# A change to a kernel

A Trainium2 kernel in Tile. Each change is traced through the code before it is run; then its result is given, and at the end why.

## The inputs

From the reference program:

~~~python
D_MODEL = 1024
BATCH = 1
SEQ = 1024
DEPTH = 1
MLA_HEADS = 8
MLA_Q_LORA = 384
MLA_KV_LORA = 256
MLA_NOPE = 64
MLA_ROPE = 32
MLA_V = 64
MLA_W = MLA_HEADS * MLA_V
ROPE_THETA = 10000.0
Q_BLOCK = 128
MLSTM_HEADS = 4
MLSTM_DH = 128
MLSTM_W = MLSTM_HEADS * MLSTM_DH
MLSTM_CHUNK = 64
CONV_WIDTH = 5
D_FF = 4 * D_MODEL
NORM_EPS = 1e-6
IN_SPLITS = (MLA_Q_LORA, MLA_KV_LORA, MLA_ROPE, MLSTM_W, MLSTM_W, MLSTM_W, MLSTM_W, 4 * MLSTM_HEADS, D_MODEL, D_MODEL)
IN_COLS = MLA_Q_LORA + MLA_KV_LORA + MLA_ROPE + 4 * MLSTM_W + 4 * MLSTM_HEADS + 2 * D_MODEL
kernel_name = "hybrid_mla_mlstm_gated_block"
_drawn_inputs = setup_inputs
def setup_inputs(seed: int = 0) -> dict:
    key = jax.random.key(seed)
    ks = jax.random.split(key, 24)
    def nrm(k, shape, fan_in):
        return jax.random.normal(k, shape, jnp.float32) * (fan_in ** -0.5)
    def gain(k, shape):
        return 1.0 + 0.02 * jax.random.normal(k, shape, jnp.float32)
    x = jax.random.normal(ks[0], (BATCH, SEQ, D_MODEL), jnp.float32)
    offset = jax.random.randint(ks[1], (BATCH, 1), 0, 1024, dtype=jnp.int32)
    positions = jnp.arange(SEQ, dtype=jnp.int32)[None, :] + offset
    fgate_base = jnp.linspace(3.0, 6.0, MLSTM_HEADS, dtype=jnp.float32)
    return {
        "x": x,
        "positions": positions,
        "norm_mix_g": gain(ks[2], (DEPTH, D_MODEL)),
        "w_in": nrm(ks[3], (DEPTH, D_MODEL, IN_COLS), D_MODEL),
        "mla_q_norm_g": gain(ks[4], (DEPTH, MLA_Q_LORA)),
        "mla_w_uq": nrm(ks[5], (DEPTH, MLA_Q_LORA, MLA_HEADS * (MLA_NOPE + MLA_ROPE)), MLA_Q_LORA),
        "mla_kv_norm_g": gain(ks[6], (DEPTH, MLA_KV_LORA)),
        "mla_w_ukv": nrm(ks[7], (DEPTH, MLA_KV_LORA, MLA_HEADS * (MLA_NOPE + MLA_V)), MLA_KV_LORA),
        "mlstm_conv_w": nrm(ks[8], (DEPTH, CONV_WIDTH, 1, 2 * MLSTM_W), CONV_WIDTH),
        "mlstm_conv_b": 0.02 * jax.random.normal(ks[9], (DEPTH, 2 * MLSTM_W), jnp.float32),
        "mlstm_igate_b": 0.1 * jax.random.normal(ks[10], (DEPTH, 2, MLSTM_HEADS), jnp.float32),
        "mlstm_fgate_b": fgate_base + 0.1 * jax.random.normal(ks[11], (DEPTH, 2, MLSTM_HEADS), jnp.float32),
        "mlstm_out_norm_g": gain(ks[12], (DEPTH, MLSTM_W)),
        "w_branch_mla": nrm(ks[13], (DEPTH, MLA_W, D_MODEL), MLA_W),
        "w_branch_mlstm": nrm(ks[14], (DEPTH, MLSTM_W, D_MODEL), MLSTM_W),
        "w_out": nrm(ks[15], (DEPTH, D_MODEL, D_MODEL), D_MODEL),
        "norm_mlp_g": gain(ks[16], (DEPTH, D_MODEL)),
        "w_mlp_up": nrm(ks[17], (DEPTH, D_MODEL, D_FF), D_MODEL),
        "w_mlp_down": nrm(ks[18], (DEPTH, D_FF, D_MODEL), D_FF),
        "norm_final_g": gain(ks[19], (D_MODEL,)),
    }
def setup_inputs(seed=0):
    import zlib
    import numpy as np
    out = dict(_drawn_inputs(seed))
    spreads = {}
    factors = {'norm_mix_g': 5.039,
     'mla_q_norm_g': 8.0,
     'mla_kv_norm_g': 8.0,
     'mlstm_conv_b': 64.0,
     'mlstm_igate_b': 64.0,
     'mlstm_out_norm_g': 37.321,
     'norm_mlp_g': 8.96,
     'norm_final_g': 8.171}
    for name, (base, spread) in spreads.items():
        noise = np.random.default_rng([zlib.crc32(name.encode()), seed]).standard_normal(out[name].shape)
        drawn = base * np.exp(spread * noise) if base else spread * noise
        out[name] = __import__('jax').numpy.asarray(drawn.astype(out[name].dtype))
    for name, factor in factors.items():
        out[name] = (out[name] * factor).astype(out[name].dtype)
    return out
~~~

## The kernel

This version passes the check below. Parts that the changes do not touch are left out, as marked.

~~~python
import math
from contextlib import ExitStack
import numpy as np
import concourse.bass as bass
import concourse.tile as tile
from concourse import mybir
from concourse.masks import make_identity
from concourse._compat import with_exitstack
F32 = mybir.dt.float32
F32R = mybir.dt.float32r
I32 = mybir.dt.int32
AF = mybir.ActivationFunctionType
ALU = mybir.AluOpType
AX = mybir.AxisListType
PSUM = bass.MemoryType.PSUM
P = 128
S = 1024
D = 1024
NT = S // P
KT = D // P
EPS = 1e-6
QL, KVL, ROPE, NOPE, VD = 384, 256, 32, 64, 64
MH = 8
LH, DH = 4, 128
DFF = 4096
IN_COLS = 4784
OFF_CQ, OFF_CKV, OFF_MQ, OFF_MK, OFF_MV, OFF_MO, OFF_MG, OFF_GA, OFF_GB = (
    0, 384, 672, 1184, 1696, 2208, 2720, 2736, 3760)
SCALE = (NOPE + ROPE) ** -0.5
CSC = 0.25 * DH ** -0.5
NEG = -1.0e30
VW = DH + 2
@with_exitstack
def kernel_body(ctx: ExitStack, tc: tile.TileContext, x, positions, norm_mix_g, w_in, mla_q_norm_g,
# ... lines 35 to 39 left out
    const = ctx.enter_context(tc.tile_pool(name="const", bufs=1))
    sm = ctx.enter_context(tc.tile_pool(name="small", bufs=4))
    sl = ctx.enter_context(tc.tile_pool(name="slots", bufs=NSLOT))
    wp = ctx.enter_context(tc.tile_pool(name="wp", bufs=NWR))
    dr = ctx.enter_context(tc.tile_pool(name="dr", bufs=16, space=bass.MemoryType.DRAM))
    psa = ctx.enter_context(tc.tile_pool(name="psa", bufs=2, space=PSUM))
    psb = ctx.enter_context(tc.tile_pool(name="psb", bufs=4, space=PSUM))
# ... lines 47 to 51 left out
    def slot(shape, dt=F32, p="s"):
        return sl.tile(shape, dt, tag="s", name=nm(p))
    def small(shape, dt=F32, tag="m", bufs=4):
        return sm.tile(shape, dt, tag=tag, name=nm("m"), bufs=bufs)
    def bankA(p="a"):
        return psa.tile([P, 1024], F32, tag="A", name=nm(p))
    def bankB(p="b"):
        return psb.tile([P, 512], F32, tag="B", name=nm(p))
    def dump(name, ap, dst):
        if name in dbg:
            nc.sync.dma_start(out=dst(dbg[name]), in_=ap)
    def split(h, l, src, scale=None):
        if scale is None:
            nc.scalar.copy(out=h, in_=src)
            nc.vector.tensor_tensor(out=l, in0=src, in1=h.bitcast(F32), op=ALU.subtract)
        else:
            nc.scalar.activation(out=h, in_=src, func=AF.Copy, scale=scale)
            nc.vector.scalar_tensor_tensor(out=l, in0=src, scalar=scale, in1=h.bitcast(F32),
                                           op0=ALU.mult, op1=ALU.subtract)
    class Stream:
        def __init__(self, ahead=2):
            self.plan, self.where, self.done, self.pos, self.ahead = [], {}, {}, 0, ahead
        def add(self, key, w, cols, K):
            N = sum(n for _, n in cols)
            per = max(1, 1024 // N)
            for k0 in range(0, K // P, per):
                kn = min(per, K // P - k0)
                self.plan.append((key, [w[k0 * P:(k0 + kn) * P, c:c + n] for c, n in cols], kn, N))
            self.where[key] = len(self.plan)
        def fetch(self, upto):
            while self.pos < min(len(self.plan), upto):
                ky, segs, kn, N = self.plan[self.pos]
                self.pos += 1
                raw = wp.tile([P, kn, N], F32, tag="wr", name=nm("wr"))
                o = 0
                for ap in segs:
                    n = ap.shape[-1]
                    nc.sync.dma_start(out=raw[:, :, o:o + n], in_=ap.rearrange("(k p) n -> p k n", p=P))
                    o += n
                h = slot([P, kn, N], F32R, "wh")
                l = slot([P, kn, N], F32R, "wl")
                split(h, l, raw)
                self.done.setdefault(ky, []).extend((h[:, k, :], l[:, k, :]) for k in range(kn))
        def get(self, key):
            self.fetch(self.where[key] + self.ahead)
            return self.done.pop(key)
    def weave(*gs):
        gs = [[g, float(tot), 0.0] for g, tot in gs]
        while gs:
            e = min(gs, key=lambda e: e[2] / e[1])
            try:
                e[2] += next(e[0])
            except StopIteration:
                gs.remove(e)
    def seq(*gs):
        for g in gs:
            yield from g
    class Tr:
        def __init__(self, kt):
            self.kt = kt
            self.h = [[None] * ((kt + 1) // 2) for _ in range(2)]
            self.l = [[None] * ((kt + 1) // 2) for _ in range(2)]
        def alloc(self, half, j):
            self.h[half][j] = slot([P, 2, 512], F32R, "th")
            self.l[half][j] = slot([P, 2, 512], F32R, "tl")
        def whole(self, half, k):
            return self.h[half][k // 2][:, k % 2, :], self.l[half][k // 2][:, k % 2, :]
        def tile(self, t, k):
            c = slice((t % 4) * P, (t % 4 + 1) * P)
            h, l = self.whole(t // 4, k)
            return h[:, c], l[:, c]
    def nat_mm(ps, tr, t, wts, extra=()):
        n = len(wts)
        for k in range(n):
            xh, xl = tr.tile(t, k)
            wh, wl = wts[k]
            nc.tensor.matmul(out=ps, lhsT=xh, rhs=wh, start=(k == 0), stop=False)
            nc.tensor.matmul(out=ps, lhsT=xh, rhs=wl, start=False, stop=False)
            nc.tensor.matmul(out=ps, lhsT=xl, rhs=wh, start=False, stop=(k == n - 1))
    def tr_mm(ps, tr, wts):
        n = tr.kt
        for k in range(n):
            for half in range(2):
                xh, xl = tr.whole(half, k)
                o = ps[:, half * 512:(half + 1) * 512]
                nc.tensor.matmul(out=o, lhsT=wts[k][0], rhs=xh, start=(k == 0), stop=False)
                nc.tensor.matmul(out=o, lhsT=wts[k][0], rhs=xl, start=False, stop=False)
            for half in range(2):
                xh, _ = tr.whole(half, k)
                o = ps[:, half * 512:(half + 1) * 512]
                nc.tensor.matmul(out=o, lhsT=wts[k][1], rhs=xh, start=False, stop=(k == n - 1))
            yield 1.3
    wi = w_in[0]
    HD = NOPE + ROPE
    GROUPS = ((0, 1, 2), (3, 4, 5), (6, 7))
    FC = 2
    w_ml, w_ga, w_at, w_mg, w_ff = Stream(), Stream(), Stream(), Stream(), Stream()
    for h in range(LH):
        cols = [(OFF_MV + h * DH, DH), (OFF_MO + h * DH, DH)]
        w_ml.add(("vo", h), wi, cols + ([(OFF_MG, 16)] if h == 0 else []), D)
        for i, off in enumerate((OFF_MQ, OFF_MK)):
            w_ml.add(("qk", h, i), wi, [(off + h * DH, DH)], D)
    for m in range(8):
        w_ga.add(("ga", m), wi, [(OFF_GA + m * P, P)], D)
    for m in range(8):
        w_ga.add(("gb", m), wi, [(OFF_GB + m * P, P)], D)
        w_ga.add(("wb", m), w_branch_mlstm[0], [(m * P, P)], LH * DH)
    w_ga.add("cq", wi, [(OFF_CQ, QL)], D)
    w_ga.add("ckv", wi, [(OFF_CKV, KVL + ROPE)], D)
    for hs in GROUPS:
        w_at.add(("uq", hs[0]), mla_w_uq[0], [(hs[0] * HD, len(hs) * HD)], QL)
        w_at.add(("ukv", hs[0]), mla_w_ukv[0], [(hs[0] * P, len(hs) * P)], KVL)
    for m in range(8):
        w_mg.add(("wa", m), w_branch_mla[0], [(m * P, P)], MH * VD)
    for n in range(2):
        w_mg.add(("wo", n), w_out[0], [(n * 512, 512)], D)
    for f0 in range(0, DFF // P, FC):
        for f in range(f0, f0 + FC):
            w_ff.add(("up", f), w_mlp_up[0], [(f * P, P)], D)
        for f in range(f0, f0 + FC):
            w_ff.add(("dn", f), w_mlp_down[0][f * P:(f + 1) * P], [(0, D)], P)
    ident = const.tile([P, P], F32, name="ident")
    make_identity(nc, ident)
    identr = const.tile([P, P], F32R, name="identr")
    nc.vector.tensor_copy(out=identr, in_=ident)
    ones_c = const.tile([P, 1], F32, name="ones_c")
    nc.vector.memset(ones_c, 1.0)
    tri, negm = [], []
    for d in range(2):
        t = const.tile([P, P], F32, name=f"tri{d}")
        nc.gpsimd.memset(t, 1.0)
        sgn = 1 if d == 0 else -1
        nc.gpsimd.affine_select(out=t, in_=t, pattern=[[sgn, P]], compare_op=ALU.is_ge, fill=0.0, base=0,
                                channel_multiplier=-sgn)
        tri.append(t)
        r = const.tile([P, P], F32R, name=f"neg{d}")
        nc.vector.tensor_scalar(out=r, in0=t, scalar1=-NEG, scalar2=NEG, op0=ALU.mult, op1=ALU.add)
        negm.append(r)
    mhalf = const.tile([P, 16], F32, name="mhalf")
    nc.gpsimd.memset(mhalf, -0.5)
    ebase = const.tile([P, 64], F32, name="ebase")
    nc.gpsimd.memset(ebase, math.e)
    def rstd(mean, n):
        t = small([P, 16], tag="rs0")
        nc.vector.tensor_scalar(out=t[:, :n], in0=mean, scalar1=EPS, scalar2=None, op0=ALU.add)
        r = small([P, 16], tag="rs1")
        nc.gpsimd.tensor_tensor(out=r[:, :n], in0=t[:, :n], in1=mhalf[:, :n], op=ALU.pow)
        return r
    vec_rows = [("gmix", norm_mix_g, 8), ("gq", mla_q_norm_g, 3), ("gkv", mla_kv_norm_g, 2),
                ("cb", mlstm_conv_b, 8), ("go", mlstm_out_norm_g, 4), ("gmlp", norm_mlp_g, 8)]
    stage = slot([P, P])
    nc.gpsimd.memset(stage, 0.0)
    vo, r0 = {}, 0
    for n, ap, k in vec_rows:
        nc.scalar.dma_start(out=stage[r0:r0 + k, :], in_=ap[0].rearrange("(k p) -> k p", p=P))
        vo[n] = r0
        r0 += k
    nc.scalar.dma_start(out=stage[r0:r0 + 40, :], in_=mlstm_conv_w[0, :, 0, :].rearrange("j (m p) -> (j m) p", p=P))
    vo["cw"] = r0
    r0 += 40
    pv = bankB()
    nc.tensor.transpose(out=pv[:, 0:P], in_=stage, identity=ident)
    vecs = const.tile([P, 80], F32, name="vecs")
    nc.vector.tensor_copy(out=vecs, in_=pv[:, 0:80])
    nc.vector.tensor_scalar(out=vecs[:, vo["go"]:vo["go"] + 4], in0=vecs[:, vo["go"]:vo["go"] + 4], scalar1=0.5,
                            scalar2=None, op0=ALU.mult)
    def vec(n, i):
        return vecs[:, vo[n] + i:vo[n] + i + 1]
    xT = Tr(8)
    for half in range(2):
        xt = []
        ms = small([P, 16], tag="ms")
        for j in range(4):
            t = half * 4 + j
            xx = slot([P, 1024], F32, "x")
            nc.sync.dma_start(out=xx, in_=x[0, t * P:(t + 1) * P, :])
            jk = slot([P, 1024], F32, "j")
            nc.scalar.activation(out=jk, in_=xx, func=AF.Square, scale=1.0 / 32.0, accum_out=ms[:, j:j + 1])
            xt.append(xx)
        r = rstd(ms[:, 0:4], 4)
        for j in range(4):
            nc.vector.tensor_scalar(out=xt[j], in0=xt[j], scalar1=r[:, j:j + 1], scalar2=None, op0=ALU.mult)
        for k in range(8):
            if k % 2 == 0:
                xT.alloc(half, k // 2)
            pb = bankB()
            for j in range(4):
                nc.tensor.transpose(out=pb[:, j * P:(j + 1) * P], in_=xt[j][:, k * P:(k + 1) * P], identity=ident)
            h, l = xT.whole(half, k)
            split(h, l, pb, vec("gmix", k))
    pos_i = const.tile([8, P], I32, name="pos_i")
    nc.scalar.dma_start(out=pos_i, in_=positions[0].rearrange("(c p) -> c p", p=P))
    pos_f = const.tile([8, P], F32, name="pos_f")
    nc.vector.tensor_copy(out=pos_f, in_=pos_i)
    pp = bankB()
    nc.tensor.transpose(out=pp[:, 0:8], in_=pos_f, identity=ident[0:8, 0:8])
    posT = const.tile([P, 8], F32, name="posT")
    nc.vector.tensor_copy(out=posT, in_=pp[:, 0:8])
    invf = (np.float64(10000.0) ** (-np.arange(0, ROPE, 2) / ROPE)).astype(np.float32)
    invt = const.tile([P, 16], F32, name="invt")
    for i in range(16):
        nc.gpsimd.memset(invt[:, i:i + 1], float(invf[i]))
    cs = const.tile([P, 2, 8, 16], F32, name="cs")
    ang = slot([P, 2, 8, 16])
    cyc = slot([P, 2, 8, 16])
    for w in range(2):
        nc.vector.tensor_tensor(out=ang[:, w], in0=posT.unsqueeze(2).broadcast_to([P, 8, 16]),
                                in1=invt.unsqueeze(1).broadcast_to([P, 8, 16]), op=ALU.mult)
        nc.vector.tensor_scalar(out=cyc[:, w], in0=ang[:, w], scalar1=float(np.float32(1 / (2 * math.pi))),
                                scalar2=0.25 if w == 0 else 0.0, op0=ALU.mult, op1=ALU.add)
    nc.vector.tensor_scalar(out=cyc, in0=cyc, scalar1=12582912.0, scalar2=None, op0=ALU.add)
    nc.vector.tensor_scalar(out=cyc, in0=cyc, scalar1=12582912.0, scalar2=None, op0=ALU.subtract)
    c1 = 6.28125
    c2 = float(np.float32(math.ldexp(round(math.ldexp(2 * math.pi - c1, 20)), -20)))
    c3 = float(np.float32(2 * math.pi - c1 - c2))
    for cc in (c1, c2, c3):
        nc.vector.scalar_tensor_tensor(out=ang, in0=cyc, scalar=-cc, in1=ang, op0=ALU.mult, op1=ALU.add)
    nc.vector.tensor_scalar(out=ang[:, 0], in0=ang[:, 0], scalar1=math.pi / 2, scalar2=None, op0=ALU.add)
    nc.vector.tensor_scalar(out=ang, in0=ang, scalar1=-3.1415925, scalar2=3.1415925, op0=ALU.max, op1=ALU.min)
    nc.scalar.activation(out=cs, in_=ang, func=AF.Sin)
    cosT, sinT = cs[:, 0], cs[:, 1]
    dump("cs", cs, lambda o: o)
    bias_bc = const.tile([P, 2, 2, 4], F32, name="bias_bc")
    nc.scalar.dma_start(out=bias_bc[:, 0], in_=mlstm_igate_b.broadcast_to([P, 2, 4]))
    nc.scalar.dma_start(out=bias_bc[:, 1], in_=mlstm_fgate_b.broadcast_to([P, 2, 4]))
    gates = const.tile([P, 2, 2, 8, 4], F32, name="gates")
    G = {}
    def gt(n, shape=(P, 64), dt=F32):
        return const.tile(list(shape), dt, name="g_" + n)
    def gs(gtmp):
        i = [0]
        def take(shape=(P, 64), dt=F32):
            n = int(np.prod(shape[1:]))
            ap = gtmp[0:shape[0], i[0]:i[0] + n]
            i[0] += n
# ... lines 287 to 289 left out
        return take
    def v4(ap):
        return ap.rearrange("p (d c h) -> p d c h", d=2, c=8)
    def gate_chain():
        gi = gates[:, 0].rearrange("p d c h -> p (d c h)")
        gf = gates[:, 1].rearrange("p d c h -> p (d c h)")
        tk = gs(slot([P, 1040], F32, "gtmp"))
        tk2 = gs(slot([P, 1040], F32, "gtmp"))
        na, mf = tk(), tk()
        nc.vector.scalar_tensor_tensor(out=na, in0=gf, scalar=-1.0, in1=gf, op0=ALU.mult, op1=ALU.min)
        nc.vector.tensor_scalar(out=mf, in0=gf, scalar1=0.0, scalar2=None, op0=ALU.min)
        e = tk()
        nc.gpsimd.tensor_tensor(out=e, in0=ebase, in1=na, op=ALU.pow)
        z, z2, pl = tk(), tk(), tk()
        nc.vector.tensor_scalar(out=z, in0=e, scalar1=2.0, scalar2=None, op0=ALU.add)
        nc.vector.reciprocal(out=z, in_=z)
        nc.vector.tensor_tensor(out=z, in0=e, in1=z, op=ALU.mult)
        nc.vector.tensor_tensor(out=z2, in0=z, in1=z, op=ALU.mult)
        nc.vector.tensor_scalar(out=pl, in0=z2, scalar1=1.0 / 17, scalar2=None, op0=ALU.mult)
        for k in range(7, 0, -1):
            nc.vector.scalar_tensor_tensor(out=pl, in0=pl, scalar=1.0 / (2 * k + 1), in1=z2, op0=ALU.add,
                                           op1=ALU.mult)
        nc.vector.scalar_tensor_tensor(out=pl, in0=pl, scalar=1.0, in1=z, op0=ALU.add, op1=ALU.mult)
        lf = tk()
        nc.vector.scalar_tensor_tensor(out=lf, in0=pl, scalar=-2.0, in1=mf, op0=ALU.mult, op1=ALU.add)
        p1 = bankB()
# ... lines 316 to 383 left out
    def mlstm_in(h):
        wt = w_ml.get(("vo", h))
        N = 2 * DH + (16 if h == 0 else 0)
        v = slot([P, 8, DH], F32, "v")
        th = slot([P, 8, DH], F32, "mo")
        per = 2 if h == 0 else 4
        for t0 in range(0, 8, per):
            pa = bankA()
            pv_ = pa.rearrange("p (t n) -> p t n", t=per)
            for j in range(per):
                nat_mm(pv_[:, j, 0:N], xT, t0 + j, wt)
                yield 2.6
            if h == 0:
                for j in range(per):
                    nc.vector.tensor_tensor(
                        out=gates[:, :, :, t0 + j, :],
                        in0=pv_[:, j, 256:272].rearrange("p (d i h) -> p i d h", d=2, i=2),
                        in1=bias_bc, op=ALU.add)
            nc.scalar.copy(out=v[:, t0:t0 + per, :], in_=pv_[:, :, 0:DH])
            nc.scalar.activation(out=th[:, t0:t0 + per, :], in_=pv_[:, :, DH:2 * DH], func=AF.Tanh, scale=0.5)
        nc.gpsimd.tensor_scalar(out=th, in0=th, scalar1=1.0, scalar2=1.0, op0=ALU.add, op1=ALU.mult)
        if h == 0:
            gate_chain()
        qk = []
        for i in range(2):
            m = i * 4 + h
            wt = w_ml.get(("qk", h, i))
            pa = bankA()
            yield from tr_mm(pa, xT, wt)
            raw = slot([P, 1024], F32, "raw")
            nc.scalar.copy(out=raw, in_=pa)
            acc = slot([P, 1024], F32, "acc")
            nc.vector.tensor_scalar(out=acc, in0=raw, scalar1=vec("cw", 2 * 8 + m), scalar2=vec("cb", m),
                                    op0=ALU.mult, op1=ALU.add)
            for j in (0, 1, 3, 4):
                o = j - 2
                a, b = max(0, -o), min(S, S - o)
                nc.vector.scalar_tensor_tensor(out=acc[:, a:b], in0=raw[:, a + o:b + o], scalar=vec("cw", j * 8 + m),
                                               in1=acc[:, a:b], op0=ALU.mult, op1=ALU.add)
            nc.scalar.activation(out=raw, in_=acc, func=AF.Tanh, scale=0.5)
            nc.vector.scalar_tensor_tensor(out=acc, in0=raw, scalar=1.0, in1=acc, op0=ALU.add, op1=ALU.mult)
            hh = slot([P, 1024], F32R, "qh")
            ll = slot([P, 1024], F32R, "ql")
            split(hh, ll, acc)
            qk.append((acc, hh, ll))
        inp[h] = (v, th, qk)
    def mlstm_core(h):
        v, th, ((_, qh, ql), (k2, kh, kl)) = inp.pop(h)
        knh = slot([P, 8, DH], F32R, "knh")
# ... lines 433 to 448 left out
        def st(c, d):
            return cst[c // 4][:, c % 4, d, :]
# ... lines 451 to 488 left out
        for q in range(2):
# ... lines 490 to 564 left out
            if h % 2 == 0:
                yT_tr.alloc(q, h // 2)
            a, b = yT_tr.whole(q, h)
            split(a, b, pb, vec("go", h))
            yield 0.45
        dump("y_mlstm", y, lambda o, h=h: o[h])
    yT_tr = Tr(4)
    siga, brb = [], []
    def gate_a():
        for m in range(8):
            wt = w_ga.get(("ga", m))
            pa = bankA()
            yield from tr_mm(pa, xT, wt)
            s = slot([P, 1024], F32, "sg")
            nc.scalar.activation(out=s, in_=pa, func=AF.Tanh, scale=0.5)
            nc.vector.tensor_scalar(out=s, in0=s, scalar1=0.5, scalar2=0.5, op0=ALU.mult, op1=ALU.add)
            dt_ = dr.tile([P, 1024], F32, tag="siga", name=nm("da"), bufs=8)
            nc.sync.dma_start(out=dt_, in_=s)
            siga.append(dt_)
    def gate_b():
        for m in range(8):
            wt = w_ga.get(("gb", m))
            pa = bankA()
            yield from tr_mm(pa, xT, wt)
            s = slot([P, 1024], F32, "sg")
            nc.scalar.activation(out=s, in_=pa, func=AF.Tanh, scale=0.5)
            nc.vector.tensor_scalar(out=s, in0=s, scalar1=0.5, scalar2=0.5, op0=ALU.mult, op1=ALU.add)
            wt = w_ga.get(("wb", m))
            pa = bankA()
            yield from tr_mm(pa, yT_tr, wt)
            nc.vector.tensor_tensor(out=s, in0=pa, in1=s, op=ALU.mult)
            dt_ = dr.tile([P, 1024], F32, tag="brb", name=nm("db"), bufs=8)
            nc.sync.dma_start(out=dt_, in_=s)
            brb.append(dt_)
            dump("brb", s, lambda o, m=m: o[m])
    TIN, TCORE, TMM = 42.0, 16.5, 10.4
    weave((mlstm_in(0), TIN))
    for h in range(LH - 1):
        weave((mlstm_core(h), TCORE), (mlstm_in(h + 1), TIN))
    weave((mlstm_core(LH - 1), TCORE), (gate_a(), 8 * TMM))
    weave((gate_b(), 1.0))
    cq, ckv = Tr(3), Tr(2)
    krope = const.tile([P, 8, ROPE], F32, name="krope")
    def rope(dst, src, t, hn, eng):
        s4 = src.rearrange("p h (a i) -> p h a i", a=2)
        d4 = dst.rearrange("p h (a i) -> p h a i", a=2)
        cb = cosT[:, t].unsqueeze(1).broadcast_to([P, hn, 16])
        sb = sinT[:, t].unsqueeze(1).broadcast_to([P, hn, 16])
        tmp = small([P, 2, 3, 16], tag="rp", bufs=3)
        for a in range(2):
            eng.tensor_tensor(out=d4[:, :, a, :], in0=s4[:, :, a, :], in1=cb, op=ALU.mult)
            eng.tensor_tensor(out=tmp[:, a, 0:hn], in0=s4[:, :, 1 - a, :], in1=sb, op=ALU.mult)
        for a in range(2):
            eng.tensor_tensor(out=d4[:, :, a, :], in0=d4[:, :, a, :], in1=tmp[:, a, 0:hn],
                              op=ALU.subtract if a == 0 else ALU.add)
    for tr, kn, key, N, g, nrm in ((cq, 3, "cq", QL, "gq", QL), (ckv, 2, "ckv", KVL + ROPE, "gkv", KVL)):
        wt = w_ga.get(key)
        for half in range(2):
            cn = []
            ms = small([P, 16], tag="ms")
            for j2 in range(2):
                pa = bankA()
                cc = slot([P, 2, 512], F32, "c")
                for j in range(2):
                    t = half * 4 + j2 * 2 + j
                    pj = pa[:, j * 512:j * 512 + N]
                    nat_mm(pj, xT, t, wt)
                    nc.scalar.activation(out=cc[:, j, 0:nrm], in_=pj[:, 0:nrm], func=AF.Square, scale=nrm ** -0.5,
                                         accum_out=ms[:, j2 * 2 + j:j2 * 2 + j + 1])
                    if N > nrm:
                        nc.scalar.copy(out=cc[:, j, nrm:N], in_=pj[:, nrm:N])
                r = rstd(ms[:, j2 * 2:j2 * 2 + 2], 2)
                for j in range(2):
                    t = half * 4 + j2 * 2 + j
                    nc.vector.tensor_scalar(out=cc[:, j, 0:nrm], in0=pa[:, j * 512:j * 512 + nrm], scalar1=r[:, j:j + 1],
                                            scalar2=None, op0=ALU.mult)
                    if N > nrm:
                        rope(krope[:, t:t + 1, :], cc[:, j, nrm:N].unsqueeze(1), t, 1, nc.gpsimd)
                cn.append(cc)
            for k in range(kn):
                if k % 2 == 0:
                    tr.alloc(half, k // 2)
                pb = bankB()
                for j in range(4):
                    nc.tensor.transpose(out=pb[:, j * P:(j + 1) * P], in_=cn[j // 2][:, j % 2, k * P:(k + 1) * P],
                                        identity=ident)
                h_, l_ = tr.whole(half, k)
                split(h_, l_, pb, vec(g, k))
    yA = [slot([P, 1024], F32, "yA") for _ in range(4)]
    qkv = {}
    def up_proj(heads):
        hn, h0 = len(heads), heads[0]
        wq, wkv = w_at.get(("uq", h0)), w_at.get(("ukv", h0))
        QT = [[slot([P, 1024], F32R, "qT") for _ in range(2)] for _ in heads]
        KTt = [[slot([P, 1024], F32R, "kT") for _ in range(2)] for _ in heads]
        VV = [slot([P, 2, hn, 2, VD], F32R, "vv") for _ in range(4)]
        for half in range(2):
            qs = []
            for j in range(4):
                t = half * 4 + j
                pa = bankA()
                nat_mm(pa[:, 0:hn * HD], cq, t, wq)
                nat_mm(pa[:, 512:512 + hn * P], ckv, t, wkv)
                pq = pa[:, 0:hn * HD].rearrange("p (h d) -> p h d", h=hn)
                pk = pa[:, 512:512 + hn * P].rearrange("p (h d) -> p h d", h=hn)
                qk_ = slot([P, 2, hn, HD], F32, "qk")
                rw = small([P, 3, ROPE], tag="rw", bufs=3)
                nc.scalar.copy(out=qk_[:, 0, :, 0:NOPE], in_=pq[:, :, 0:NOPE])
                nc.scalar.copy(out=rw[:, 0:hn], in_=pq[:, :, NOPE:HD])
                nc.scalar.copy(out=qk_[:, 1, :, 0:NOPE], in_=pk[:, :, 0:NOPE])
                rope(qk_[:, 0, :, NOPE:HD], rw[:, 0:hn], t, hn, nc.gpsimd)
                nc.gpsimd.tensor_copy(out=qk_[:, 1, :, NOPE:HD],
                                      in_=krope[:, t:t + 1, :].broadcast_to([P, hn, ROPE]))
                vt = VV[t // 2][:, t % 2]
                split(vt[:, :, 0, :], vt[:, :, 1, :], pk[:, :, NOPE:P])
                qs.append(qk_)
                yield 2.1
            for i in range(hn):
                for w, T in ((0, QT), (1, KTt)):
                    pb = bankB()
                    for j in range(4):
                        nc.tensor.transpose(out=pb[0:HD, j * P:(j + 1) * P], in_=qs[j][:, w, i, :], identity=ident)
                    c = slice(half * 512, (half + 1) * 512)
                    split(T[i][0][0:HD, c], T[i][1][0:HD, c], pb[0:HD, :])
                    yield 0.45
        for i, hd in enumerate(heads):
            qkv[hd] = (QT[i], KTt[i], VV, i)
    probs = {}
    def scores(hd, q):
        (qh, ql), (kh, kl), _, _ = qkv[hd]
        probs[hd, q] = []
        for j in range(2):
            t = slice((q * 2 + j) * P, (q * 2 + j + 1) * P)
            pa = bankA()
            for kk in range(2):
                o = pa[:, kk * 512:(kk + 1) * 512]
                c = slice(kk * 512, (kk + 1) * 512)
                nc.tensor.matmul(out=o, lhsT=qh[0:HD, t], rhs=kh[0:HD, c], start=True, stop=False)
                nc.tensor.matmul(out=o, lhsT=qh[0:HD, t], rhs=kl[0:HD, c], start=False, stop=False)
                nc.tensor.matmul(out=o, lhsT=ql[0:HD, t], rhs=kh[0:HD, c], start=False, stop=True)
            st_ = small([P, 4], tag="st", bufs=12)
            nc.vector.tensor_reduce(out=st_[:, 0:1], in_=pa, axis=AX.X, op=ALU.max)
            nc.vector.tensor_scalar(out=st_[:, 1:2], in0=st_[:, 0:1], scalar1=-SCALE, scalar2=None, op0=ALU.mult)
            pn = slot([P, 1024], F32, "P")
            nc.scalar.activation(out=pn, in_=pa, func=AF.Exp, scale=SCALE, bias=st_[:, 1:2], accum_out=st_[:, 2:3])
            nc.vector.reciprocal(out=st_[:, 3:4], in_=st_[:, 2:3])
            nc.gpsimd.tensor_scalar(out=pn, in0=pn, scalar1=st_[:, 3:4], scalar2=1.0, op0=ALU.mult, op1=ALU.mult)
            probs[hd, q].append(pn)
            yield 1.3
    def values(hd, q):
        _, _, VV, i = qkv[hd]
        Pn = probs.pop((hd, q))
        po = bankB("av")
        for k2 in range(4):
            pb = bankB()
            for k in range(2):
                for j in range(2):
                    nc.tensor.transpose(out=pb[:, (k * 2 + j) * P:(k * 2 + j + 1) * P],
                                        in_=Pn[j][:, (k2 * 2 + k) * P:(k2 * 2 + k + 1) * P], identity=ident)
            pt = slot([P, 2, 512], F32R, "pt")
            split(pt[:, 0], pt[:, 1], pb)
            for k in range(2):
                kt = k2 * 2 + k
                vv = VV[kt // 2][:, kt % 2, i].rearrange("p a d -> p (a d)")
                c = slice(k * 256, (k + 1) * 256)
                nc.tensor.matmul(out=po[:, 0:256], lhsT=vv, rhs=pt[:, 0, c], start=(kt == 0), stop=False)
                nc.tensor.matmul(out=po[:, 0:256], lhsT=vv, rhs=pt[:, 1, c], start=False, stop=(kt == 7))
            yield 0.87
        lo, hi = (slice(0, 64), slice(64, 128)) if hd % 2 == 0 else (slice(64, 128), slice(0, 64))
        yo = yA[hd // 2][lo, q * 256:(q + 1) * 256]
        nc.scalar.copy(out=yo, in_=po[hi, 0:256])
        nc.vector.tensor_tensor(out=yo, in0=po[lo, 0:256], in1=yo, op=ALU.add)
    prev = None
    for heads in GROUPS:
        if prev is not None:
            weave((values(*prev), 1.0))
            prev = None
        weave((up_proj(heads), 1.0))
        for hd in heads:
            for q in range(4):
                if prev is None:
                    weave((scores(hd, q), 1.0))
                else:
                    weave((scores(hd, q), 2.6), (values(*prev), 3.5))
                prev = (hd, q)
    weave((values(*prev), 1.0))
    for m in range(4):
        dump("y_attn", yA[m], lambda o, m=m: o[m])
    yAt = Tr(4)
    for half in range(2):
        for k in range(4):
            if k % 2 == 0:
                yAt.alloc(half, k // 2)
            a, b = yAt.whole(half, k)
            split(a, b, yA[k][:, half * 512:(half + 1) * 512])
# ... lines 760 to 764 left out
        wt = w_mg.get(("wa", m))
# ... lines 766 to 769 left out
        pa = bankA()
# ... lines 771 to 773 left out
        for half in range(2):
# ... lines 775 to 779 left out
    for half in range(2):
        xn = []
        ms = small([P, 16], tag="ms")
# ... lines 783 to 805 left out
    for f0 in range(0, DFF // P, FC):
# ... lines 807 to 821 left out
        for t in range(8):
# ... lines 823 to 837 left out
            if last:
                ms = small([P, 16], tag="ms")
                y = slot([P, 1024], F32, "o")
                nc.scalar.activation(out=y, in_=xm[t], func=AF.Square, scale=1.0 / 32.0, accum_out=ms[:, 0:1])
                r = rstd(ms[:, 0:1], 1)
                nc.vector.scalar_tensor_tensor(out=y, in0=xm[t], scalar=r[:, 0:1], in1=gf, op0=ALU.mult, op1=ALU.mult)
                nc.sync.dma_start(out=out[0, t * P:(t + 1) * P, :], in_=y)
NSLOT, NWR = 42, 3
_INS = ["x", "positions", "norm_mix_g", "w_in", "mla_q_norm_g", "mla_w_uq", "mla_kv_norm_g", "mla_w_ukv",
        "mlstm_conv_w", "mlstm_conv_b", "mlstm_igate_b", "mlstm_fgate_b", "mlstm_out_norm_g", "w_branch_mla",
        "w_branch_mlstm", "w_out", "norm_mlp_g", "w_mlp_up", "w_mlp_down", "norm_final_g"]
def kernel(**inputs):
# ... lines 850 to 853 left out
    for name in _INS:
        a = np.ascontiguousarray(inputs[name])
        arrays[f"in_{name}"] = a
        args.append(nc.dram_tensor(f"in_{name}", a.shape, mybir.dt.from_np(a.dtype), kind="ExternalInput").ap())
    args.append(nc.dram_tensor("out_0", (1, S, D), F32, kind="ExternalOutput").ap())
# ... lines 859 to 863 left out
~~~

## The check

Each version is built for the chip and then run in the instruction-level simulator with its race detector on. The run must end, and the outputs must be finite and agree with the reference within bounds. A version can fail by a data race, a semaphore race, a deadlock, NaN or inf, wrong values, a read of memory that it has not written, or a refusal by the build. The simulator fills memory that was never written with NaN and refuses most reads of bytes that still belong to an earlier tile. Tile gives a tile its slot at its first write; tiles of one tag take their slots in the order in which the code first writes them, while other ready work may be reordered; a deadlock over slots is found when the kernel is built.

## Change 1, to the kernel above

~~~diff
--- before.py
+++ after.py
@@ -153,11 +153,11 @@
             w_ml.add(("qk", h, i), wi, [(off + h * DH, DH)], D)
     for m in range(8):
         w_ga.add(("ga", m), wi, [(OFF_GA + m * P, P)], D)
+    w_ga.add("cq", wi, [(OFF_CQ, QL)], D)
+    w_ga.add("ckv", wi, [(OFF_CKV, KVL + ROPE)], D)
     for m in range(8):
         w_ga.add(("gb", m), wi, [(OFF_GB + m * P, P)], D)
         w_ga.add(("wb", m), w_branch_mlstm[0], [(m * P, P)], LH * DH)
-    w_ga.add("cq", wi, [(OFF_CQ, QL)], D)
-    w_ga.add("ckv", wi, [(OFF_CKV, KVL + ROPE)], D)
     for hs in GROUPS:
         w_at.add(("uq", hs[0]), mla_w_uq[0], [(hs[0] * HD, len(hs) * HD)], QL)
         w_at.add(("ukv", hs[0]), mla_w_ukv[0], [(hs[0] * P, len(hs) * P)], KVL)
@@ -170,6 +170,15 @@
             w_ff.add(("up", f), w_mlp_up[0], [(f * P, P)], D)
         for f in range(f0, f0 + FC):
             w_ff.add(("dn", f), w_mlp_down[0][f * P:(f + 1) * P], [(0, D)], P)
+    xt = [slot([P, 1024], F32, "x") for _ in range(8)]
+    for t in range(4):
+        nc.sync.dma_start(out=xt[t], in_=x[0, t * P:(t + 1) * P, :])
+    stage = const.tile([80, P], F32, name="stage")
+    nc.scalar.dma_start(out=stage[0:8, :], in_=norm_mix_g[0].rearrange("(k p) -> k p", p=P))
+    w_ml.fetch(2)
+    for t in range(4, 8):
+        nc.sync.dma_start(out=xt[t], in_=x[0, t * P:(t + 1) * P, :])
+    w_ml.fetch(w_ml.where["vo", 0] + 2)
     ident = const.tile([P, P], F32, name="ident")
     make_identity(nc, ident)
     identr = const.tile([P, P], F32R, name="identr")
@@ -189,8 +198,6 @@
         negm.append(r)
     mhalf = const.tile([P, 16], F32, name="mhalf")
     nc.gpsimd.memset(mhalf, -0.5)
-    ebase = const.tile([P, 64], F32, name="ebase")
-    nc.gpsimd.memset(ebase, math.e)
     def rstd(mean, n):
         t = small([P, 16], tag="rs0")
         nc.vector.tensor_scalar(out=t[:, :n], in0=mean, scalar1=EPS, scalar2=None, op0=ALU.add)
@@ -199,81 +206,87 @@
         return r
     vec_rows = [("gmix", norm_mix_g, 8), ("gq", mla_q_norm_g, 3), ("gkv", mla_kv_norm_g, 2),
                 ("cb", mlstm_conv_b, 8), ("go", mlstm_out_norm_g, 4), ("gmlp", norm_mlp_g, 8)]
-    stage = slot([P, P])
-    nc.gpsimd.memset(stage, 0.0)
     vo, r0 = {}, 0
     for n, ap, k in vec_rows:
-        nc.scalar.dma_start(out=stage[r0:r0 + k, :], in_=ap[0].rearrange("(k p) -> k p", p=P))
+        if r0:
+            nc.gpsimd.dma_start(out=stage[r0:r0 + k, :], in_=ap[0].rearrange("(k p) -> k p", p=P))
         vo[n] = r0
         r0 += k
-    nc.scalar.dma_start(out=stage[r0:r0 + 40, :], in_=mlstm_conv_w[0, :, 0, :].rearrange("j (m p) -> (j m) p", p=P))
+    nc.gpsimd.dma_start(out=stage[r0:r0 + 40, :], in_=mlstm_conv_w[0, :, 0, :].rearrange("j (m p) -> (j m) p", p=P))
     vo["cw"] = r0
     r0 += 40
     pv = bankB()
-    nc.tensor.transpose(out=pv[:, 0:P], in_=stage, identity=ident)
+    nc.tensor.transpose(out=pv[:, 0:8], in_=stage[0:8], identity=ident[0:8, 0:8])
+    vmix = const.tile([P, 8], F32, name="vmix")
+    nc.vector.tensor_copy(out=vmix, in_=pv[:, 0:8])
     vecs = const.tile([P, 80], F32, name="vecs")
-    nc.vector.tensor_copy(out=vecs, in_=pv[:, 0:80])
-    nc.vector.tensor_scalar(out=vecs[:, vo["go"]:vo["go"] + 4], in0=vecs[:, vo["go"]:vo["go"] + 4], scalar1=0.5,
-                            scalar2=None, op0=ALU.mult)
+    def late_vecs():
+        pv = bankB()
+        nc.tensor.transpose(out=pv[:, 0:r0], in_=stage[0:r0], identity=ident[0:r0, 0:r0])
+        nc.vector.tensor_copy(out=vecs[:, 0:r0], in_=pv[:, 0:r0])
+        nc.vector.tensor_scalar(out=vecs[:, vo["go"]:vo["go"] + 4], in0=vecs[:, vo["go"]:vo["go"] + 4], scalar1=0.5,
+                                scalar2=None, op0=ALU.mult)
     def vec(n, i):
         return vecs[:, vo[n] + i:vo[n] + i + 1]
     xT = Tr(8)
-    for half in range(2):
-        xt = []
+    def norm_x(t):
         ms = small([P, 16], tag="ms")
-        for j in range(4):
-            t = half * 4 + j
-            xx = slot([P, 1024], F32, "x")
-            nc.sync.dma_start(out=xx, in_=x[0, t * P:(t + 1) * P, :])
-            jk = slot([P, 1024], F32, "j")
-            nc.scalar.activation(out=jk, in_=xx, func=AF.Square, scale=1.0 / 32.0, accum_out=ms[:, j:j + 1])
-            xt.append(xx)
-        r = rstd(ms[:, 0:4], 4)
-        for j in range(4):
-            nc.vector.tensor_scalar(out=xt[j], in0=xt[j], scalar1=r[:, j:j + 1], scalar2=None, op0=ALU.mult)
+        jk = slot([P, 1024], F32, "j")
+        nc.scalar.activation(out=jk, in_=xt[t], func=AF.Square, scale=1.0 / 32.0, accum_out=ms[:, 0:1])
+        r = rstd(ms[:, 0:1], 1)
+        nc.vector.tensor_scalar(out=xt[t], in0=xt[t], scalar1=r[:, 0:1], scalar2=None, op0=ALU.mult)
+    def transpose_x(half):
         for k in range(8):
             if k % 2 == 0:
                 xT.alloc(half, k // 2)
             pb = bankB()
             for j in range(4):
-                nc.tensor.transpose(out=pb[:, j * P:(j + 1) * P], in_=xt[j][:, k * P:(k + 1) * P], identity=ident)
+                nc.tensor.transpose(out=pb[:, j * P:(j + 1) * P], in_=xt[half * 4 + j][:, k * P:(k + 1) * P],
+                                    identity=ident)
             h, l = xT.whole(half, k)
-            split(h, l, pb, vec("gmix", k))
-    pos_i = const.tile([8, P], I32, name="pos_i")
-    nc.scalar.dma_start(out=pos_i, in_=positions[0].rearrange("(c p) -> c p", p=P))
-    pos_f = const.tile([8, P], F32, name="pos_f")
-    nc.vector.tensor_copy(out=pos_f, in_=pos_i)
-    pp = bankB()
-    nc.tensor.transpose(out=pp[:, 0:8], in_=pos_f, identity=ident[0:8, 0:8])
-    posT = const.tile([P, 8], F32, name="posT")
-    nc.vector.tensor_copy(out=posT, in_=pp[:, 0:8])
-    invf = (np.float64(10000.0) ** (-np.arange(0, ROPE, 2) / ROPE)).astype(np.float32)
-    invt = const.tile([P, 16], F32, name="invt")
-    for i in range(16):
-        nc.gpsimd.memset(invt[:, i:i + 1], float(invf[i]))
+            split(h, l, pb, vmix[:, k:k + 1])
+    for t in range(4):
+        norm_x(t)
+    transpose_x(0)
+    for t in range(4, 8):
+        norm_x(t)
+    late_vecs()
     cs = const.tile([P, 2, 8, 16], F32, name="cs")
-    ang = slot([P, 2, 8, 16])
-    cyc = slot([P, 2, 8, 16])
-    for w in range(2):
-        nc.vector.tensor_tensor(out=ang[:, w], in0=posT.unsqueeze(2).broadcast_to([P, 8, 16]),
-                                in1=invt.unsqueeze(1).broadcast_to([P, 8, 16]), op=ALU.mult)
-        nc.vector.tensor_scalar(out=cyc[:, w], in0=ang[:, w], scalar1=float(np.float32(1 / (2 * math.pi))),
-                                scalar2=0.25 if w == 0 else 0.0, op0=ALU.mult, op1=ALU.add)
-    nc.vector.tensor_scalar(out=cyc, in0=cyc, scalar1=12582912.0, scalar2=None, op0=ALU.add)
-    nc.vector.tensor_scalar(out=cyc, in0=cyc, scalar1=12582912.0, scalar2=None, op0=ALU.subtract)
-    c1 = 6.28125
-    c2 = float(np.float32(math.ldexp(round(math.ldexp(2 * math.pi - c1, 20)), -20)))
-    c3 = float(np.float32(2 * math.pi - c1 - c2))
-    for cc in (c1, c2, c3):
-        nc.vector.scalar_tensor_tensor(out=ang, in0=cyc, scalar=-cc, in1=ang, op0=ALU.mult, op1=ALU.add)
-    nc.vector.tensor_scalar(out=ang[:, 0], in0=ang[:, 0], scalar1=math.pi / 2, scalar2=None, op0=ALU.add)
-    nc.vector.tensor_scalar(out=ang, in0=ang, scalar1=-3.1415925, scalar2=3.1415925, op0=ALU.max, op1=ALU.min)
-    nc.scalar.activation(out=cs, in_=ang, func=AF.Sin)
     cosT, sinT = cs[:, 0], cs[:, 1]
-    dump("cs", cs, lambda o: o)
+    def rotary():
+        pos_i = const.tile([8, P], I32, name="pos_i")
+        nc.gpsimd.dma_start(out=pos_i, in_=positions[0].rearrange("(c p) -> c p", p=P))
+        pos_f = const.tile([8, P], F32, name="pos_f")
+        nc.vector.tensor_copy(out=pos_f, in_=pos_i)
+        pp = bankB()
+        nc.tensor.transpose(out=pp[:, 0:8], in_=pos_f, identity=ident[0:8, 0:8])
+        posT = const.tile([P, 8], F32, name="posT")
+        nc.vector.tensor_copy(out=posT, in_=pp[:, 0:8])
+        invf = (np.float64(10000.0) ** (-np.arange(0, ROPE, 2) / ROPE)).astype(np.float32)
+        invt = const.tile([P, 16], F32, name="invt")
+        for i in range(16):
+            nc.gpsimd.memset(invt[:, i:i + 1], float(invf[i]))
+        ang = slot([P, 2, 8, 16])
+        cyc = slot([P, 2, 8, 16])
+        for w in range(2):
+            nc.vector.tensor_tensor(out=ang[:, w], in0=posT.unsqueeze(2).broadcast_to([P, 8, 16]),
+                                    in1=invt.unsqueeze(1).broadcast_to([P, 8, 16]), op=ALU.mult)
+            nc.vector.tensor_scalar(out=cyc[:, w], in0=ang[:, w], scalar1=float(np.float32(1 / (2 * math.pi))),
+                                    scalar2=0.25 if w == 0 else 0.0, op0=ALU.mult, op1=ALU.add)
+        nc.vector.tensor_scalar(out=cyc, in0=cyc, scalar1=12582912.0, scalar2=None, op0=ALU.add)
+        nc.vector.tensor_scalar(out=cyc, in0=cyc, scalar1=12582912.0, scalar2=None, op0=ALU.subtract)
+        c1 = 6.28125
+        c2 = float(np.float32(math.ldexp(round(math.ldexp(2 * math.pi - c1, 20)), -20)))
+        c3 = float(np.float32(2 * math.pi - c1 - c2))
+        for cc in (c1, c2, c3):
+            nc.vector.scalar_tensor_tensor(out=ang, in0=cyc, scalar=-cc, in1=ang, op0=ALU.mult, op1=ALU.add)
+        nc.vector.tensor_scalar(out=ang[:, 0], in0=ang[:, 0], scalar1=math.pi / 2, scalar2=None, op0=ALU.add)
+        nc.vector.tensor_scalar(out=ang, in0=ang, scalar1=-3.1415925, scalar2=3.1415925, op0=ALU.max, op1=ALU.min)
+        nc.scalar.activation(out=cs, in_=ang, func=AF.Sin)
+        dump("cs", cs, lambda o: o)
     bias_bc = const.tile([P, 2, 2, 4], F32, name="bias_bc")
-    nc.scalar.dma_start(out=bias_bc[:, 0], in_=mlstm_igate_b.broadcast_to([P, 2, 4]))
-    nc.scalar.dma_start(out=bias_bc[:, 1], in_=mlstm_fgate_b.broadcast_to([P, 2, 4]))
+    nc.gpsimd.dma_start(out=bias_bc[:, 0], in_=mlstm_igate_b.broadcast_to([P, 2, 4]))
+    nc.gpsimd.dma_start(out=bias_bc[:, 1], in_=mlstm_fgate_b.broadcast_to([P, 2, 4]))
     gates = const.tile([P, 2, 2, 8, 4], F32, name="gates")
     G = {}
     def gt(n, shape=(P, 64), dt=F32):
@@ -298,12 +311,12 @@
         na, mf = tk(), tk()
         nc.vector.scalar_tensor_tensor(out=na, in0=gf, scalar=-1.0, in1=gf, op0=ALU.mult, op1=ALU.min)
         nc.vector.tensor_scalar(out=mf, in0=gf, scalar1=0.0, scalar2=None, op0=ALU.min)
-        e = tk()
-        nc.gpsimd.tensor_tensor(out=e, in0=ebase, in1=na, op=ALU.pow)
         z, z2, pl = tk(), tk(), tk()
-        nc.vector.tensor_scalar(out=z, in0=e, scalar1=2.0, scalar2=None, op0=ALU.add)
-        nc.vector.reciprocal(out=z, in_=z)
-        nc.vector.tensor_tensor(out=z, in0=e, in1=z, op=ALU.mult)
+        nc.scalar.activation(out=z, in_=na, func=AF.Tanh, scale=-0.5)
+        nc.vector.tensor_scalar(out=z2, in0=z, scalar1=3.0, scalar2=None, op0=ALU.add)
+        nc.vector.reciprocal(out=z2, in_=z2)
+        nc.vector.tensor_scalar(out=z, in0=z, scalar1=-1.0, scalar2=1.0, op0=ALU.mult, op1=ALU.add)
+        nc.vector.tensor_tensor(out=z, in0=z, in1=z2, op=ALU.mult)
         nc.vector.tensor_tensor(out=z2, in0=z, in1=z, op=ALU.mult)
         nc.vector.tensor_scalar(out=pl, in0=z2, scalar1=1.0 / 17, scalar2=None, op0=ALU.mult)
         for k in range(7, 0, -1):
@@ -391,6 +404,8 @@
             pa = bankA()
             pv_ = pa.rearrange("p (t n) -> p t n", t=per)
             for j in range(per):
+                if h == 0 and t0 + j == 4:
+                    transpose_x(1)
                 nat_mm(pv_[:, j, 0:N], xT, t0 + j, wt)
                 yield 2.6
             if h == 0:
@@ -570,8 +585,8 @@
         dump("y_mlstm", y, lambda o, h=h: o[h])
     yT_tr = Tr(4)
     siga, brb = [], []
-    def gate_a():
-        for m in range(8):
+    def gate_a(ms):
+        for m in ms:
             wt = w_ga.get(("ga", m))
             pa = bankA()
             yield from tr_mm(pa, xT, wt)
@@ -597,12 +612,6 @@
             nc.sync.dma_start(out=dt_, in_=s)
             brb.append(dt_)
             dump("brb", s, lambda o, m=m: o[m])
-    TIN, TCORE, TMM = 42.0, 16.5, 10.4
-    weave((mlstm_in(0), TIN))
-    for h in range(LH - 1):
-        weave((mlstm_core(h), TCORE), (mlstm_in(h + 1), TIN))
-    weave((mlstm_core(LH - 1), TCORE), (gate_a(), 8 * TMM))
-    weave((gate_b(), 1.0))
     cq, ckv = Tr(3), Tr(2)
     krope = const.tile([P, 8, ROPE], F32, name="krope")
     def rope(dst, src, t, hn, eng):
@@ -617,39 +626,50 @@
         for a in range(2):
             eng.tensor_tensor(out=d4[:, :, a, :], in0=d4[:, :, a, :], in1=tmp[:, a, 0:hn],
                               op=ALU.subtract if a == 0 else ALU.add)
-    for tr, kn, key, N, g, nrm in ((cq, 3, "cq", QL, "gq", QL), (ckv, 2, "ckv", KVL + ROPE, "gkv", KVL)):
-        wt = w_ga.get(key)
-        for half in range(2):
-            cn = []
-            ms = small([P, 16], tag="ms")
-            for j2 in range(2):
-                pa = bankA()
-                cc = slot([P, 2, 512], F32, "c")
-                for j in range(2):
-                    t = half * 4 + j2 * 2 + j
-                    pj = pa[:, j * 512:j * 512 + N]
-                    nat_mm(pj, xT, t, wt)
-                    nc.scalar.activation(out=cc[:, j, 0:nrm], in_=pj[:, 0:nrm], func=AF.Square, scale=nrm ** -0.5,
-                                         accum_out=ms[:, j2 * 2 + j:j2 * 2 + j + 1])
-                    if N > nrm:
-                        nc.scalar.copy(out=cc[:, j, nrm:N], in_=pj[:, nrm:N])
-                r = rstd(ms[:, j2 * 2:j2 * 2 + 2], 2)
-                for j in range(2):
-                    t = half * 4 + j2 * 2 + j
-                    nc.vector.tensor_scalar(out=cc[:, j, 0:nrm], in0=pa[:, j * 512:j * 512 + nrm], scalar1=r[:, j:j + 1],
-                                            scalar2=None, op0=ALU.mult)
-                    if N > nrm:
-                        rope(krope[:, t:t + 1, :], cc[:, j, nrm:N].unsqueeze(1), t, 1, nc.gpsimd)
-                cn.append(cc)
-            for k in range(kn):
-                if k % 2 == 0:
-                    tr.alloc(half, k // 2)
-                pb = bankB()
-                for j in range(4):
-                    nc.tensor.transpose(out=pb[:, j * P:(j + 1) * P], in_=cn[j // 2][:, j % 2, k * P:(k + 1) * P],
-                                        identity=ident)
-                h_, l_ = tr.whole(half, k)
-                split(h_, l_, pb, vec(g, k))
+    def latents():
+        for tr, kn, key, N, g, nrm in ((cq, 3, "cq", QL, "gq", QL), (ckv, 2, "ckv", KVL + ROPE, "gkv", KVL)):
+            wt = w_ga.get(key)
+            for half in range(2):
+                cn = []
+                ms = small([P, 16], tag="ms")
+                for j2 in range(2):
+                    pa = bankA()
+                    cc = slot([P, 2, 512], F32, "c")
+                    for j in range(2):
+                        t = half * 4 + j2 * 2 + j
+                        pj = pa[:, j * 512:j * 512 + N]
+                        nat_mm(pj, xT, t, wt)
+                        yield N * 24 / 2400
+                        nc.scalar.activation(out=cc[:, j, 0:nrm], in_=pj[:, 0:nrm], func=AF.Square, scale=nrm ** -0.5,
+                                             accum_out=ms[:, j2 * 2 + j:j2 * 2 + j + 1])
+                        if N > nrm:
+                            nc.scalar.copy(out=cc[:, j, nrm:N], in_=pj[:, nrm:N])
+                    r = rstd(ms[:, j2 * 2:j2 * 2 + 2], 2)
+                    for j in range(2):
+                        t = half * 4 + j2 * 2 + j
+                        nc.vector.tensor_scalar(out=cc[:, j, 0:nrm], in0=pa[:, j * 512:j * 512 + nrm], scalar1=r[:, j:j + 1],
+                                                scalar2=None, op0=ALU.mult)
+                        if N > nrm:
+                            rope(krope[:, t:t + 1, :], cc[:, j, nrm:N].unsqueeze(1), t, 1, nc.gpsimd)
+                    cn.append(cc)
+                for k in range(kn):
+                    if k % 2 == 0:
+                        tr.alloc(half, k // 2)
+                    pb = bankB()
+                    for j in range(4):
+                        nc.tensor.transpose(out=pb[:, j * P:(j + 1) * P], in_=cn[j // 2][:, j % 2, k * P:(k + 1) * P],
+                                            identity=ident)
+                    h_, l_ = tr.whole(half, k)
+                    split(h_, l_, pb, vec(g, k))
+                    yield 0.45
+    TIN, TCORE, TMM = 42.0, 16.5, 10.4
+    weave((mlstm_in(0), TIN))
+    weave((mlstm_core(0), TCORE), (seq(gate_a((0,)), mlstm_in(1), gate_a((1,))), TIN + 2 * TMM))
+    rotary()
+    weave((mlstm_core(1), TCORE), (seq(mlstm_in(2), gate_a((2, 3))), TIN + 2 * TMM))
+    weave((mlstm_core(2), TCORE), (seq(mlstm_in(3), gate_a((4, 5))), TIN + 2 * TMM))
+    weave((mlstm_core(3), TCORE), (seq(gate_a((6, 7)), latents()), 2 * TMM + 58.0))
+    weave((gate_b(), 1.0))
     yA = [slot([P, 1024], F32, "yA") for _ in range(4)]
     qkv = {}
     def up_proj(heads):
@@ -715,7 +735,8 @@
         _, _, VV, i = qkv[hd]
         Pn = probs.pop((hd, q))
         po = bankB("av")
-        for k2 in range(4):
+        pts = {}
+        def flip(k2):
             pb = bankB()
             for k in range(2):
                 for j in range(2):
@@ -723,6 +744,12 @@
                                         in_=Pn[j][:, (k2 * 2 + k) * P:(k2 * 2 + k + 1) * P], identity=ident)
             pt = slot([P, 2, 512], F32R, "pt")
             split(pt[:, 0], pt[:, 1], pb)
+            pts[k2] = pt
+        flip(0)
+        for k2 in range(4):
+            if k2 < 3:
+                flip(k2 + 1)
+            pt = pts.pop(k2)
             for k in range(2):
                 kt = k2 * 2 + k
                 vv = VV[kt // 2][:, kt % 2, i].rearrange("p a d -> p (a d)")
@@ -734,20 +761,21 @@
         yo = yA[hd // 2][lo, q * 256:(q + 1) * 256]
         nc.scalar.copy(out=yo, in_=po[hi, 0:256])
         nc.vector.tensor_tensor(out=yo, in0=po[lo, 0:256], in1=yo, op=ALU.add)
-    prev = None
+    LAG = 2
+    pend = []
     for heads in GROUPS:
-        if prev is not None:
-            weave((values(*prev), 1.0))
-            prev = None
+        while pend:
+            weave((values(*pend.pop(0)), 1.0))
         weave((up_proj(heads), 1.0))
         for hd in heads:
             for q in range(4):
-                if prev is None:
+                if len(pend) < LAG:
                     weave((scores(hd, q), 1.0))
                 else:
-                    weave((scores(hd, q), 2.6), (values(*prev), 3.5))
-                prev = (hd, q)
-    weave((values(*prev), 1.0))
+                    weave((scores(hd, q), 2.6), (values(*pend.pop(0)), 3.5))
+                pend.append((hd, q))
+    while pend:
+        weave((values(*pend.pop(0)), 1.0))
     for m in range(4):
         dump("y_attn", yA[m], lambda o, m=m: o[m])
     yAt = Tr(4)
@@ -842,7 +870,7 @@
                 r = rstd(ms[:, 0:1], 1)
                 nc.vector.scalar_tensor_tensor(out=y, in0=xm[t], scalar=r[:, 0:1], in1=gf, op0=ALU.mult, op1=ALU.mult)
                 nc.sync.dma_start(out=out[0, t * P:(t + 1) * P, :], in_=y)
-NSLOT, NWR = 42, 3
+NSLOT, NWR = 50, 3
 _INS = ["x", "positions", "norm_mix_g", "w_in", "mla_q_norm_g", "mla_w_uq", "mla_kv_norm_g", "mla_w_ukv",
         "mlstm_conv_w", "mlstm_conv_b", "mlstm_igate_b", "mlstm_fgate_b", "mlstm_out_norm_g", "w_branch_mla",
         "w_branch_mlstm", "w_out", "norm_mlp_g", "w_mlp_up", "w_mlp_down", "norm_final_g"]
~~~

### Trace

1. The diff, hunk by hunk.
- H1: `"cq"`, `"ckv"` move ahead of `("gb", m)` in the `w_ga` plan.
- H2: eight `xt` slots (tag "s") load up front; `stage` becomes a `const` tile `[80, P]`; two early `w_ml.fetch` calls.
- H3: `ebase` goes.
- H4: the `stage` memset goes; small DMAs move to gpsimd; new `vmix`, `late_vecs`, `norm_x`, `transpose_x`, `rotary`.
- H5: `gate_chain` forms `z` from Tanh.
- H6: `transpose_x(1)` runs inside `mlstm_in(0)`.
- H7: `gate_a(ms)` takes a subset.
- H8, H9: the latent loop becomes the generator `latents`; new weave order.
- H10, H11: `values` flips one block ahead (tags "B", "s").
- H12: `LAG = 2`.
- H13: `NSLOT` goes from 42 to 50.

2. H13: how large is one slot of tag "s"? `[P, 1024]` fp32 is 4096 B per partition, and so is `[P, 2, 512]`. Weight pieces: N=272 gives `per = 3`, 3264 B; N=128 gives 8×128×4 = 4096 B. `VV` is 2×3×2×64×4 = 3072 B. But `gate_chain` has `slot([P, 1040], F32, "gtmp")`, 4160 B. Tiles of one tag are sized to the largest, so every slot is 4160 B, if no left-out tile is larger. 4160 is a multiple of 32. The pool went from 42×4160 = 174720 B to 50×4160 = 208000 B.

3. H13: the limit. The Trainium skill ("SBUF — State Buffer") gives 224 KiB active per partition, less 16 KiB of DMA-descriptor scratch: about 208 KiB, 212992 B. It warns that 192 KiB is the trn1 value, so that figure is not used.

4. H13: the sum in bytes per partition.
- `sl`: 208000.
- `wp`, tag "wr": `NWR = 3` × 4096 = 12288. Running total 220288.

This is 7296 B above 212992 before `const` and `sm` are counted.
- `const`, printed tiles: `ident` 512, `identr` 512, `tri` 1024, `negm` 1024, `ones_c` 32, `mhalf` 64, `stage` 512, `vmix` 32, `vecs` 320, `cs` 1024, `pos_i` 512, `pos_f` 512, `posT` 32, `invt` 64, `bias_bc` 64, `gates` 512, `krope` 1024. Sum 7776.
- `sm`, printed tags: "rs0", "rs1", "ms" 256 each; "rp" 3×384 = 1152; "rw" 1152; "st" 12×32 = 384. Sum 3456.

Total 231520 B. All four pools are entered on `ctx` at the top and are open together. The total exceeds even the full 224 KiB, 229376 B, by 2144 B.

5. Does the 4160 B slot agree with the passing code? The old total is 174720 + 12288 + 7488 (`const` with `ebase`, without `stage` and `vmix`) + 3456 = 197952 B, which fits under 212992. No disagreement arises. Suppose slots were only 4096 B: 204800 + 12288 = 217088 B, still more than 4,000 B above the usable size. The gate tiles of `gt` in the left-out part of `gate_chain` are not counted; left-out tiles only add. The printed pools cannot be placed in SBUF.

6. H1, H7, H9: is each `w_ga` key fetched before its `pop`? The get order is ga0 to ga7, "cq", "ckv", then gb0, wb0 and on. It equals the new plan order. `get` fetches up to `where[key] + ahead`, so every key is in `done`. Each `m` from 0 to 7 is taken once in rising order, so `siga[m]` keeps its index.

7. H2, H4: who writes `stage` with the memset gone? Rows 0:8 come from the scalar DMA; rows 8:11, 11:13, 13:21, 21:25, 25:33 from the gpsimd DMAs; rows 33:73 from the conv weights. `r0` ends at 73. The transposes read `stage[0:8]` and `stage[0:r0]`, never rows 73:80. `vecs[:, 0:r0]` is written, and the highest read is `vec("cw", 4*8+7)`, column 72. `vmix` is copied from `pv[:, 0:8]` before `transpose_x(0)`. The gpsimd DMAs copy without touching PSUM. `w_ml.fetch(2)` uses `slot`, `wp` and `split`, all defined above it.

8. H5: the algebra. With u = tanh(-na/2) and e = exp(na), e = (1-u)/(1+u), so e/(e+2) = (1-u)/(3+u). The code builds `z2 = 1/(u+3)`, `z = 1-u`, then their product, and overwrites `z2` afterwards. The forget bias is 3 to 6 and the pre-activation spreads by about 5. For large |gf|, `1-u` carries an absolute error near 1e-7, small against the gate sum. The denominator stays between 3 and 4, so nothing is infinite. One `tk()` fewer is taken. Whether the left-out lines still name `e` or `ebase` is not visible here.

9. H6: for h=0, `per = 2`; trips t0=0 and 2 read tiles 0 to 3 from half 0. At t0=4, j=0, `transpose_x(1)` allocates and writes half 1 before `nat_mm` reads tile 4. It uses tag "B" while `pa` of tag "A" is still unwritten. `norm_x(4..7)` is traced earlier, so the scaled `xt` is what gets transposed.

10. H9: `rotary()` is traced before `latents`, so `cs` is written ahead of the first `rope`. In `latents`, the yield after `nat_mm` leaves one `pa` of tag "A" open while `mlstm_core(3)` proceeds; its use of "A" and "B" is left out. Slot demand there: `xT` 16, `yT_tr` 8, `cq` 8, `ckv` 4, plus weights and the core's own tiles. The full count cannot be formed from the printed lines, and a slot deadlock stays possible.

11. H10, H11: tag "B" has 4 banks. `flip(0)` and `flip(1)` take two `pb`; each is released by its `split`, which depends on no later matmul. `po` is first written at kt=0 and held to the end. Three banks at most are needed. `start=(kt == 0)` clears only the bank of `po`, and the transposes go to other tiles. At k2=3 no flip is issued and `pts.pop(3)` finds the tile from k2=2.

12. H12: `pend` holds two entries, so up to six `pn` tiles are live. `while pend` drains before each `up_proj`. Attention holds `yA` 4, `cq`/`ckv` 12, `QT`/`KTt` 12, `VV` 4, `pn` 6, `pt` 2, about 40 before weights. Every `(hd, q)` reaches `values` exactly once.

13. Weighing. Steps 6 to 9, 11 and 12 close on printed lines. Step 10 leaves a possible slot deadlock, unproven. Steps 4 and 5 give a fault that is certain on every schedule: 50 slots of 4160 B with `wp`, `const` and `sm` need at least 231520 B per partition against about 212992 B usable. It is met at allocation, before any run. The forecast is a refusal by the build for lack of SBUF space.

Verdict before the run: the build refuses it (chance of passing: 3 in 100).

### Result

The version was refused by the build.

~~~text
ValueError: Not enough space for pool "slots" with 203.125 kb per partition, max_allocated=0 in MemoryType.SB. There was 195.1875 kb per partition left
  Pool allocated at kernel.py:42
  line 888, in kernel: kernel_body(tc, *args)
~~~

## Trying a fix

Steps 4 and 5 found this: 203.125 kb for "slots" is 50×4160 B; 195.1875 kb left is 199872 B. Minus `wp`'s 12288 B, 45 slots fit. `NSLOT` must fall; `w_ga`'s prefetch and the overlap of `latents` with `mlstm_core(3)`, sized for 50 slots, must need fewer.

~~~diff
--- before.py
+++ after.py
@@ -146,5 +146,5 @@
     GROUPS = ((0, 1, 2), (3, 4, 5), (6, 7))
     FC = 2
-    w_ml, w_ga, w_at, w_mg, w_ff = Stream(), Stream(), Stream(), Stream(), Stream()
+    w_ml, w_ga, w_at, w_mg, w_ff = Stream(), Stream(1), Stream(), Stream(), Stream()
     for h in range(LH):
         cols = [(OFF_MV + h * DH, DH), (OFF_MO + h * DH, DH)]
@@ -669,5 +669,6 @@
     weave((mlstm_core(1), TCORE), (seq(mlstm_in(2), gate_a((2, 3))), TIN + 2 * TMM))
     weave((mlstm_core(2), TCORE), (seq(mlstm_in(3), gate_a((4, 5))), TIN + 2 * TMM))
-    weave((mlstm_core(3), TCORE), (seq(gate_a((6, 7)), latents()), 2 * TMM + 58.0))
+    weave((mlstm_core(3), TCORE), (gate_a((6, 7)), 2 * TMM))
+    weave((latents(), 1.0))
     weave((gate_b(), 1.0))
     yA = [slot([P, 1024], F32, "yA") for _ in range(4)]
@@ -871,5 +872,5 @@
                 nc.vector.scalar_tensor_tensor(out=y, in0=xm[t], scalar=r[:, 0:1], in1=gf, op0=ALU.mult, op1=ALU.mult)
                 nc.sync.dma_start(out=out[0, t * P:(t + 1) * P, :], in_=y)
-NSLOT, NWR = 50, 3
+NSLOT, NWR = 45, 3
 _INS = ["x", "positions", "norm_mix_g", "w_in", "mla_q_norm_g", "mla_w_uq", "mla_kv_norm_g", "mla_w_ukv",
         "mlstm_conv_w", "mlstm_conv_b", "mlstm_igate_b", "mlstm_fgate_b", "mlstm_out_norm_g", "w_branch_mla",
~~~

45×4160 + 12288 = 199488 B leaves 384 B. The risk is a slot deadlock. In `latents`, the "ckv" pass holds `xT` 16, `yT_tr` 8, `cq` 8, `ckv` 2, weights 6, one prefetched piece 2 and `cc` 2: 44. Attention with `LAG = 2` reaches about 43. The woven cores carry two extra prefetched slots against three added over 42, but their own tiles are left out, so a deadlock remains the main doubt. Chance of passing: 66 in 100.

The patched version passed the check.

The run confirms the space cause: with 45 slots the pools fit and no deadlock arose; the patched version was not run on a chip. It cures the fault. It gives up the overlap of `latents` with `mlstm_core(3)` and one piece of `w_ga` prefetch. That these "must need fewer" is not shown: it guesses at the left-out core, and no run tested 45 slots without those edits.

## Why change 1 failed

The rule that decides the case is that an SBUF pool takes, for each of its tags, `bufs` times the largest tile of that tag, set beside every other open SBUF pool. The largest printed tile of tag "s" is the gate scratch `slot([P, 1040], F32, "gtmp")`, not a 1024-column tile. The passing kernel has the same tile; `NSLOT` = 42 held its pool to 174720 B. By the sum in the try, 46 slots would leave 8512 B, too little for `wp` (not run).

On a chip. The build refuses this version, so no program exists and nothing reaches a chip.

The trace in hindsight. Steps 2 to 4 decided it, and their slot size and pool size hold, so no left-out tile of tag "s" is larger. Step 13 overstates one point: it counts step 8 as closed on printed lines, although step 8 left open whether the left-out lines still name `e` or `ebase`. The sums 7776, 3456, 231520 and 197952 recount correctly. Step 4 counted printed tiles only, 11232 B for `const` and `sm`. Against about 208 KiB usable, the room left when "slots" was placed implies about 13,000 B taken, the rest likely from left-out tiles; `wp` was likely not yet placed. Step 10's open question is not answered: the patched version no longer weaves `latents` with `mlstm_core(3)`, so its run says nothing of that weave. It settles steps 7, 8, 9, 11 and 12 for the simulator check, and shows no slot deadlock in the new order with 45 slots.

To carry over. When a change raises `bufs` of an SBUF pool, multiply it by the largest tile of the tag, which may be an odd scratch tile such as `[P, 1040]`, and add the other open SBUF pools against about 208 KiB per partition.
